# A change to a kernel

A Trainium2 kernel in raw Bass. Each change is traced through the code before it is run; then its result is given, and at the end why.

## The inputs

From the reference program:

~~~python
D_MODEL = 1024
BATCH = 1
SEQ = 2048
DEPTH = 1
HEAD_DIM = 64
NA_HEADS = 8
SWA_HEADS = 8
SWA_KV_HEADS = 2
A_WIDTH = NA_HEADS * HEAD_DIM
B_WIDTH = SWA_HEADS * HEAD_DIM
B_KV_WIDTH = SWA_KV_HEADS * HEAD_DIM
MIX_WIDTH = A_WIDTH + B_WIDTH
IN_WIDTH = 3 * A_WIDTH + B_WIDTH + 2 * B_KV_WIDTH
GRID_W = 64
NA_ROWS_MAX = 8
NA_COLS = 16
NA_QROWS = 2
NA_QCOLS = 16
NA_HCOLS = NA_COLS + NA_QCOLS
SWA_WINDOW = 128
SWA_BLOCK = 128
ROPE_THETA = 500000.0
ROPE_DIM = HEAD_DIM // 4
D_FF = -(-8 * D_MODEL // (3 * 256)) * 256
RMS_EPS = 1e-6
NEG_INF = -1e30
kernel_name = "hybrid_natten_swa_sink_encoder_block"
_drawn_inputs = setup_inputs
def setup_inputs(seed: int = 0) -> dict:
    key = jax.random.key(seed)
    ks = jax.random.split(key, 14)
    f32 = jnp.float32
    def nrm(k, shape, scale):
        return jax.random.normal(k, shape, f32) * scale
    def gain(k, shape):
        return 1.0 + 0.05 * jax.random.normal(k, shape, f32)
    return {
        "x": jax.random.normal(ks[0], (BATCH, SEQ, D_MODEL), f32),
        "g_norm_mix": gain(ks[1], (DEPTH, D_MODEL)),
        "w_in": nrm(ks[2], (DEPTH, D_MODEL, IN_WIDTH), D_MODEL ** -0.5),
        "na_rpb": nrm(ks[3], (DEPTH, NA_HEADS, 2 * NA_ROWS_MAX - 1, 2 * NA_COLS - 1), 0.2),
        "swa_sink": nrm(ks[4], (DEPTH, SWA_HEADS), 0.5),
        "g_out_na": gain(ks[5], (DEPTH, A_WIDTH)),
        "g_out_swa": gain(ks[6], (DEPTH, B_WIDTH)),
        "w_out": nrm(ks[7], (DEPTH, MIX_WIDTH, D_MODEL), MIX_WIDTH ** -0.5),
        "g_norm_ffn": gain(ks[8], (DEPTH, D_MODEL)),
        "w_gate": nrm(ks[9], (DEPTH, D_MODEL, D_FF), D_MODEL ** -0.5),
        "w_up": nrm(ks[10], (DEPTH, D_MODEL, D_FF), D_MODEL ** -0.5),
        "w_down": nrm(ks[11], (DEPTH, D_FF, D_MODEL), D_FF ** -0.5),
        "g_final": gain(ks[12], (D_MODEL,)),
    }
def setup_inputs(seed=0):
    import zlib
    import numpy as np
    out = dict(_drawn_inputs(seed))
    spreads = {}
    factors = {'swa_sink': 8.0}
    for name, (base, spread) in spreads.items():
        noise = np.random.default_rng([zlib.crc32(name.encode()), seed]).standard_normal(out[name].shape)
        drawn = base * np.exp(spread * noise) if base else spread * noise
        out[name] = __import__('jax').numpy.asarray(drawn.astype(out[name].dtype))
    for name, factor in factors.items():
        out[name] = (out[name] * factor).astype(out[name].dtype)
    return out
~~~

## The kernel

This version passes the check below. Parts that the changes do not touch are left out, as marked.

~~~python
# ... lines 1 to 3 stand in the diff
from concourse import mybir
ALU = mybir.AluOpType
ACT = mybir.ActivationFunctionType
F32 = mybir.dt.float32
F32R = mybir.dt.float32r
P = 128
BANK = 512
D = 1024
S = 2048
HD = 64
GW = 64
NAH, SWH, SWKV = 8, 8, 2
AW = NAH * HD
KT = D // P
NT = S // P
HS = S // 2
HT = NT // 2
FF = 2816
EPS = 1e-6
SCALE = HD ** -0.5
HEADS = 2 * NAH + SWH + SWKV
ROPE = HD // 4
HALF = ROPE // 2
MASKED = 1e30
ROWS_REL, COLS_REL = 16, 48
BIAS_COLS = 1280
PAD_R, PAD_C = 23, 63
def project_phase(nc, x, g_mix, w_in, rpb, cos2, sin2, ident_in, zeros_in, qk_dram,
                  v_near_dram, v_win_dram, pad_dram, rel_dram, near_mask_in, near_pool):
    with ExitStack() as ctx:
        def sb(name, shape, dt=F32):
            return ctx.enter_context(nc.sbuf_tensor(name, shape, dt))
        def sem(name):
            return nc.alloc_semaphore(name)
        XS, RAW = 3, 4
        xn = sb("x_normed", [P, D])
        gmix = sb("g_mix_rows", [P, D])
        raw = sb("w_raw", [P, RAW, 1024])
        hT_hi = sb("hT_hi", [P, KT, S], F32R)
        hT_lo = sb("hT_lo", [P, KT, S], F32R)
        w_hi = sb("w_hi", [P, KT, BANK], F32R)
        w_lo = sb("w_lo", [P, KT, BANK], F32R)
        xt = sb("x_tile", [P, XS, D])
        ident = sb("ident1", [P, P])
        out_hi = sb("stage_hi", [P, 2, BANK], F32R)
        out_lo = sb("stage_lo", [P, 2, BANK], F32R)
        cosb = sb("cos_rows", [P, NT, ROPE])
        sinb = sb("sin_rows", [P, NT, ROPE])
        rope_c = sb("rope_c", [P, SWH, ROPE])
        rope_s = sb("rope_s", [P, SWH, ROPE])
        ssq = sb("ssq1", [P, NT])
        msq = sb("msq1", [P, NT])
        inv = sb("inv1", [P, NT])
        rstd = sb("rstd1", [P, NT])
        tok = xt
        mm = ctx.enter_context(nc.psum_tensor("proj_psum", [P, 4, BANK], F32))
        tp = ctx.enter_context(nc.psum_tensor("turn_psum", [P, 2, 2 * BANK], F32))
        x_in = [sem(f"x_in{i}") for i in range(XS)]
        w_arrived = [sem(f"w_arrived{i}") for i in range(RAW)]
        const_in, rope_in = sem("const_in1"), sem("rope_in")
        squared, mean_done, inv_done = sem("squared"), sem("mean_done"), sem("inv_done")
        rstd_done, normed, turned = sem("rstd_done"), sem("normed"), sem("turned")
        h_hi_done, h_lo_done = sem("h_hi_done"), sem("h_lo_done")
        w_hi_done, w_lo_done = sem("w_hi_done"), sem("w_lo_done")
        proj_done, panel_read = sem("proj_done"), sem("panel_read")
        res_hi, res_lo = sem("res_hi"), sem("res_lo")
        tok_done, rope_step, roped, tok_turned = sem("tok_done"), sem("rope_step"), sem("roped"), sem("tok_turned")
        stored = [sem(f"stored{i}") for i in range(2)]
        v_stored = [sem(f"v_stored{i}") for i in range(2)]
        v_stored_by_pool = [sem(f"v_stored_by_pool{i}") for i in range(2)]
        table_made, near_in = sem("table_made"), sem("near_in")
        ones_set, table_loaded = sem("ones_set"), sem("table_loaded")
        slices = [(p, slice(0, KT), slice(g * P, (g + 1) * P)) for p in (0, 1) for g in range(4)]
        slices += [(p, slice(2 * i, 2 * i + 2), slice(0, BANK)) for p in (2, 3) for i in range(4)]
        slices += [(4, slice(4 * i, 4 * i + 4), slice(0, 256)) for i in range(2)]
        w_view = w_in.rearrange("(k p) n -> p k n", p=P)
        x_view = x.rearrange("(t p) d -> t p d", p=P)
        rel, mask, _ = near_pool
        near_parts = [(rel[:, e, :], rel_dram[e]) for e in range(2)]
        near_parts += [(mask[:, ck, c:c + BIAS_COLS // 2], near_mask_in[:, ck, c:c + BIAS_COLS // 2])
# ... lines 84 to 187 left out
        def _(pool):
# ... lines 189 to 201 left out
            for h in range(NAH):
                for qr in range(8):
                    src = bass.AP(pad_dram.tensor, (h * PAD_R + 7 - qr) * PAD_C + 15,
# ... lines 205 to 214 left out
        def _(act):
# ... lines 216 to 220 left out
            act.dma_start(gmix[:], g_mix.broadcast_to([P, D])).then_inc(const_in, 16)
            load_x(1)
            load_x(2)
            def turn_hi(t):
                act.wait_ge(turned, t + 1)
                nc.scalar.copy(hT_hi[:, :, t * P:(t + 1) * P],
# ... lines 227 to 239 left out
            def split_hi(n):
                wait_panel(act, n)
                act.wait_ge(w_arrived[n % RAW], 16 * (n // RAW + 1))
                nc.scalar.copy(w_part(w_hi, n), raw_of(n)).then_inc(w_hi_done, 1)
            def turn_tok_hi(t):
# ... lines 245 to 247 left out
                nc.scalar.copy(out_hi[:, m % 2, 0:w], tp[:, t % 2, 0:w]).then_inc(res_hi, 1)
# ... lines 249 to 275 left out
        def _(dve):
# ... lines 277 to 281 left out
            def normed_tile(n):
                dve.wait_ge(squared, n + 1)
                nc.vector.tensor_scalar(msq[:, n:n + 1], ssq[:, n:n + 1], 1.0 / D, EPS,
                                        ALU.mult, ALU.add).then_inc(mean_done, 1)
# ... lines 286 to 290 left out
                nc.vector.scalar_tensor_tensor(out=xn[:], in0=xt[:, n % XS, :], scalar=rstd[:, n:n + 1],
                                               in1=gmix[:], op0=ALU.mult, op1=ALU.mult).then_inc(normed, 1)
# ... lines 293 to 301 left out
            def rope(t):
                heads, tt, done = (SWH, t % NT, 3 * (t - NT)) if t < 2 * NT else (SWKV, t % NT, 3 * (t - NT))
                v = tok[:, t % 2, 0:heads * HD].rearrange("p (h d) -> p h d", d=HD)
                cos = cosb[:, tt:tt + 1, :].broadcast_to([P, heads, ROPE])
                sin = sinb[:, tt:tt + 1, :].broadcast_to([P, heads, ROPE])
                dve.wait_ge(tok_done, t + 1)
                nc.vector.tensor_tensor(rope_c[:, 0:heads, :], v[:, :, 0:ROPE], cos, ALU.mult).then_inc(rope_step, 1)
                nc.vector.tensor_tensor(rope_s[:, 0:heads, 0:HALF], v[:, :, HALF:ROPE], sin[:, :, 0:HALF],
                                        ALU.mult).then_inc(rope_step, 1)
                nc.vector.tensor_tensor(rope_s[:, 0:heads, HALF:ROPE], v[:, :, 0:HALF], sin[:, :, HALF:ROPE],
                                        ALU.mult).then_inc(rope_step, 1)
# ... lines 313 to 328 left out
            for m in range(QK_STEPS):
# ... lines 330 to 332 left out
                else:
                    low = nc.vector.scalar_tensor_tensor(out=staged(out_lo, m), in0=result(m), scalar=-SCALE,
                                                         in1=staged(out_hi, m), op0=ALU.mult, op1=ALU.subtract)
# ... lines 336 to 393 left out
                    pe.wait_ge(w_lo_done, 8 + 4 * (p - 2) + (k // 2 if p < 4 else k // 4) + 1)
                    pe.matmul(mm[:, m % 4, 0:w], hT_hi[:, k, toks], w_hi[:, k, 0:w], start=(k == 0), stop=False)
                    pe.matmul(mm[:, m % 4, 0:w], hT_hi[:, k, toks], w_lo[:, k, 0:w], start=False, stop=False)
                    last = pe.matmul(mm[:, m % 4, 0:w], hT_lo[:, k, toks], w_hi[:, k, 0:w], start=False,
                                     stop=(k == KT - 1))
                    if k % 2 and k < KT - 1 and t % NT == NT - 1:
                        last.then_inc(panel_read, 1)
                last.then_inc(proj_done, 1)
                if t > NT:
                    turn_tok(t - 1)
            turn_tok(3 * NT - 1)
class Tiles:
    def __init__(self, near):
        self.near = near
        self.unit = 256 if near else 128
        self.portions = [(0, 1), (1, 3), (3, 5), (5, 8)] if near else [(0, 2), (2, 6), (6, 10), (10, 16)]
    def chunks(self, t):
        if self.near:
            return key_rows(t // 4)[1] // 4
        return 2 if t in (0, NT - 1) else 3
    def new_portions(self, t):
        def last(t):
            end = sum(key_rows(t // 4)) // 4 if self.near else min(t + 2, NT)
            return next(i for i, (lo, hi) in enumerate(self.portions) if end <= hi)
        return range(0 if t == 0 else last(t - 1) + 1, last(t) + 1)
    def keys(self, ap, t):
        if self.near:
            (r0, rows), c0 = key_rows(t // 4), key_col(t % 4)
            return ap.rearrange("p (r c) -> p r c", c=GW)[:, r0:r0 + rows, c0:c0 + 32]
        k0 = max(t - 1, 0) * P
        return ap[:, k0:k0 + self.chunks(t) * P]
    def value_chunk(self, t, j):
        if self.near:
            return (key_rows(t // 4)[0] // 4 + j) * 4 + t % 4
        return max(t - 1, 0) + j
    def score_cols(self, t):
        n = self.chunks(t) * P
        if self.near:
            return 0, 0, n
        if t == 0:
            return 1 + P, 1 + P, 2 + 3 * P
        return (1, 0, 1 + n) if t == NT - 1 else (1, 1, 2 + n)
def attention_phase(nc, qk_dram, v_near_dram, v_win_dram, rel_dram, win_mask_in, sink_in, ident_in,
                    o_dram, near_pool, w_pool, w_out, g_na, g_swa):
    NEAR, WIN = Tiles(True), Tiles(False)
    ROUNDS, NEAR_ROUNDS, UNITS = 8, 4, 2 * NT
    TURN_LAG, PV_LAG, NORM_LAG = 5, 7, 2
    OUT_LAG = PV_LAG + 1
    SC_BUFS, SN_BUFS, PT_BANKS, PT_BUFS, O_BANKS = 4, 8, 2, 4, 2
    W = 3 * P + 2
    ROW_KINDS = ((0, 12, 4, 1), (384, 16, 0, 3), (896, 12, 0, 4))
    with ExitStack() as ctx:
        def sb(n, shape, dt=F32):
            return ctx.enter_context(nc.sbuf_tensor(f"att_{n}", shape, dt))
        def sem(n):
            return nc.alloc_semaphore(f"att_{n}")
        q_st = sb("q_stack", [P, 2, S], F32R)
        k_st = sb("k_stack", [P, 2, 2, S], F32R)
        v_sb = sb("values", [P, 32, P])
        ident = sb("ident", [P, P])
        sn = sb("neg_scores", [P, SN_BUFS, BANK])
        pr = sb("probs", [P, SN_BUFS, BANK])
        pt = sb("probs_turned", [P, PT_BUFS, 4 * P])
        o_st = sb("o_stage", [P, 2, BANK])
        negmax = sb("negmax", [P, SN_BUFS])
        total = sb("total", [P, SN_BUFS])
        rtotal = sb("rtotal", [P, SN_BUFS])
        win_mask = sb("win_mask", [P, 3 * P])
        sinks = sb("sinks", [P, SWH])
        w_raw = sb("w_out_raw", [P, 2, D])
        gcol = sb("g_out", [P, KT])
        rel, mask, bias = near_pool
        sc = ctx.enter_context(nc.psum_tensor("att_scores", [P, 4, BANK], F32))
        tp = ctx.enter_context(nc.psum_tensor("att_turned", [P, 2, BANK], F32))
        op = ctx.enter_context(nc.psum_tensor("att_out", [P, 2, BANK], F32))
        q_in = [sem(f"q_in{b}") for b in range(4)]
        k_in = [sem(f"k_in{b}") for b in range(4)]
        v_in = [sem(f"v_in{b}") for b in range(4)]
        ident_arrived, win_in, rel_in = sem("ident_in"), sem("win_in"), sem("rel_in")
        bias_made, sinks_negated = sem("bias_made"), sem("sinks_negated")
# ... lines 474 to 480 stand in the diff
        o_stored = [sem(f"o_stored{i}") for i in range(2)]
        def stream(eng, stages):
            deepest = max(lag for lag, _ in stages)
            def step(kind, next_kind, r, s, first=False, last=False):
                for lag, stage in stages:
                    u = s - lag
                    if (first and u < 0) or (last and u >= UNITS):
                        continue
                    stage(kind if u < UNITS else next_kind, r + u // UNITS, u % UNITS)
            def body(kind, next_kind, r, last=False):
                for s in range(deepest, UNITS + deepest):
                    step(kind, next_kind, r, s, last=last)
            for s in range(deepest):
                step(NEAR, NEAR, 0, s, first=True)
            with eng.Fori(0, NEAR_ROUNDS - 1) as r:
                body(NEAR, NEAR, r)
            body(NEAR, WIN, NEAR_ROUNDS - 1)
            with eng.Fori(NEAR_ROUNDS, ROUNDS - 1) as r:
                body(WIN, WIN, r)
            body(WIN, WIN, ROUNDS - 1, last=True)
        block = ctx.enter_context(nc.Block())
        def f32(ap):
            return ap.bitcast(F32)
        @block.sync
        def _(sp):
            heads = qk_dram.rearrange("l (h d) s -> l d h s", d=HD)
            def load_q(kind, r, b):
                qs = slice(b * BANK, (b + 1) * BANK)
                pair = bass.ds(2 * r, 2) if kind.near else bass.ds(2 * NAH - NEAR_ROUNDS + r, 2, SWH // SWKV)
                for part in range(2):
                    sp.dma_start(f32(q_st[part * HD:(part + 1) * HD, :, qs]), heads[part, :, pair, qs]) \
                        .then_inc(q_in[b], 16)
            def load_k(kind, r, b):
                lo, hi = kind.portions[b]
                ks = slice(lo * kind.unit, hi * kind.unit)
                pair = bass.ds(NAH + 2 * r, 2) if kind.near else slice(2 * NAH + SWH, HEADS)
                for part in range(2):
                    for twice in range(2):
                        sp.dma_start(f32(k_st[twice * HD:(twice + 1) * HD, :, part, ks]), heads[part, :, pair, ks]) \
                            .then_inc(k_in[b], 16)
            def load_v(kind, r, b):
                lo, hi = kind.portions[b]
                if kind.near:
                    sp.dma_start(v_sb[:, 4 * lo:4 * hi, :],
                                 v_near_dram[lo:hi, :, :, bass.ds(r * P, P)].rearrange("g w p f -> p (g w) f")) \
                        .then_inc(v_in[b], 16)
                else:
                    sp.dma_start(v_sb[:, lo:hi, :], v_win_dram[lo * P:hi * P, :].rearrange("(c p) f -> p c f", p=P)) \
                        .then_inc(v_in[b], 16)
            def load_rel(r):
                sp.dma_start(rel[:], rel_dram[bass.ds(2 * r, 2)].rearrange("h p f -> p h f")).then_inc(rel_in, 16)
            def store(r, b):
                sp.wait_ge(o_copied, O_BANKS + 4 * r + b + 1)
                sp.dma_start(o_dram[bass.ds(r * P, P), b * BANK:(b + 1) * BANK], o_st[:, b % 2, :]) \
                    .then_inc(o_stored[b % 2], 16)
            def advance(kind, r):
                load_keys = kind.near or isinstance(r, int)
                for b in range(4):
                    sp.wait_ge(scored, UNITS * r + 8 * (b + 1))
                    load_q(kind, r + 1, b)
                    if load_keys:
                        load_k(kind, r + 1, b)
                        sp.wait_ge(pv_done, PT_BUFS // 2 + NT * r + 4 * (b + 1))
                        load_v(kind, r + 1, b)
                    store(r, b)
            load_q(NEAR, 0, 0)
            load_k(NEAR, 0, 0)
            load_k(NEAR, 0, 1)
            sp.dma_start(ident[:], ident_in).then_inc(ident_arrived, 16)
            load_v(NEAR, 0, 0)
            load_v(NEAR, 0, 1)
            load_q(NEAR, 0, 1)
            for b in range(2, 4):
                load_q(NEAR, 0, b)
                load_k(NEAR, 0, b)
                load_v(NEAR, 0, b)
            sp.dma_start(win_mask[:], win_mask_in).then_inc(win_in, 16)
            sp.dma_start(sinks[:], sink_in.broadcast_to([P, SWH])).then_inc(win_in, 16)
            with sp.Fori(0, NEAR_ROUNDS - 1) as r:
                sp.wait_ge(bias_made, 3 * r + 3)
                load_rel(r + 1)
                advance(NEAR, r)
            advance(WIN, NEAR_ROUNDS - 1)
            with sp.Fori(NEAR_ROUNDS, ROUNDS - 1) as r:
                advance(WIN, r)
            for b in range(4):
                store(ROUNDS - 1, b)
            for i in range(2):
                sp.wait_ge(o_stored[i], 16 * (2 * ROUNDS + 1))
        @block.gpsimd
        def _(pool):
            def make_bias(r):
                pool.wait_ge(rel_in, 16 * r + 16)
                for kind, (at, rows, j0, freed) in enumerate(ROW_KINDS):
                    pool.wait_ge(shifted, UNITS * r + 8 * freed)
                    for e in range(2):
                        for ck, c0 in enumerate((16, 8, 0)):
                            out = bias[:, e, ck, at:at + rows * 32].rearrange("p (r c) -> p r c", c=32)
                            m = mask[:, ck, at:at + rows * 32].rearrange("p (r c) -> p r c", c=32)
                            b = rel[:, e, :].rearrange("p (j c) -> p j c", c=COLS_REL)[:, j0:j0 + rows, c0:c0 + 32]
                            last = nc.gpsimd.tensor_tensor(out, m, b, ALU.subtract)
                    last.then_inc(bias_made, 1)
            def load_w(k):
                if k < 4:
                    pool.dma_start(w_raw[:, k % 2, :], w_out[k * P:(k + 1) * P, :]).then_inc(w_in[k % 2], 32)
                    return
                for e in range(2):
                    r0 = AW + (k - 4 + 4 * e) * HD
                    pool.dma_start(w_raw[e * HD:(e + 1) * HD, k % 2, :], w_out[r0:r0 + HD, :]) \
                        .then_inc(w_in[k % 2], 16)
            pool.sem_inc(rel_in, 16)
            with pool.Fori(0, NEAR_ROUNDS) as r:
                make_bias(r)
            with nc.allow_non_contiguous_dma(reason="gains, one for each partition"):
                pool.dma_start(gcol[:, 0:4], g_na.rearrange("a (k p) -> p (a k)", p=P)).then_inc(gains_in, 16)
                for e in range(2):
                    pool.dma_start(gcol[e * HD:(e + 1) * HD, 4:8],
                                   g_swa[:, e * 4 * HD:(e + 1) * 4 * HD].rearrange("a (k p) -> p (a k)", p=HD)) \
                        .then_inc(gains_in, 16)
            load_w(0)
            load_w(1)
            pool.wait_ge(gains_in, 48)
            def wait_units(step):
                pool.wait_ge(shifted, UNITS * (NEAR_ROUNDS + 1) + 5 * step)
            for k in range(KT):
                raw, w_hi, w_lo = w_raw[:, k % 2, :], w_pool[:, k, :], w_pool[:, KT + k, :]
                pool.wait_ge(w_in[k % 2], 32 * (k // 2 + 1))
                wait_units(3 * k)
                nc.gpsimd.tensor_scalar(raw, raw, gcol[:, k:k + 1], None, ALU.mult).then_inc(w_scaled, 1)
                pool.wait_ge(w_scaled, k + 1)
                wait_units(3 * k + 1)
                nc.gpsimd.tensor_copy(w_hi, raw).then_inc(w_hi_done, 1)
                pool.wait_ge(w_hi_done, k + 1)
                wait_units(3 * k + 2)
                nc.gpsimd.tensor_tensor(w_lo, raw, w_hi, ALU.subtract).then_inc(w_lo_done, 1)
                if k + 2 < KT:
                    pool.wait_ge(w_lo_done, k + 1)
                    load_w(k + 2)
        @block.scalar
        def _(act):
            def exp(kind, r, u):
                i, t = u % SN_BUFS, u // 2
                _, lo, hi = kind.score_cols(t)
                act.wait_ge(shifted, UNITS * (r + 1) + u + 1)
# ... lines 625 to 636 stand in the diff
                e, i, t = u % 2, u % SN_BUFS, u // 2
                n = kind.chunks(t) * P
                c0, _, _ = kind.score_cols(t)
                dve.wait_ge(exped, UNITS * r + u + 1)
                if kind.near:
                    if u % 8 == 0 and t // 4 != 2:
                        dve.wait_ge(bias_made, 3 * r + {0: 1, 1: 2, 3: 3}[t // 4])
                    b, cb = t // 4, t % 4
# ... lines 645 to 659 stand in the diff
                dve.sem_inc(may_shift, 1)
                nc.vector.tensor_tensor_reduce(sn[:, i, c0:c0 + n], sc[:, u % SC_BUFS, 0:n], add, 1.0, start,
                                               ALU.add, ALU.min, negmax[:, i:i + 1]).then_inc(shifted, 1)
            def invert(kind, r, u):
                i = u % SN_BUFS
                dve.wait_ge(exped, SN_BUFS + UNITS * r + u + 1)
                nc.vector.reciprocal(rtotal[:, i:i + 1], total[:, i:i + 1]).then_inc(summed, 1)
            def normalise(kind, r, u):
                i, t = u % SN_BUFS, u // 2
                n = kind.chunks(t) * P
                c0, _, _ = kind.score_cols(t)
                dve.wait_ge(summed, UNITS * r + u + 1)
                nc.vector.tensor_scalar(pr[:, i, c0:c0 + n], pr[:, i, c0:c0 + n], rtotal[:, i:i + 1], None,
                                        ALU.mult).then_inc(probs_done, 1)
            def results(kind, r, u):
                if u % 8 != 7:
                    return
                b = u // 8
                dve.wait_ge(pv_done, PT_BUFS // 2 + NT * r + 4 * (b + 1))
                dve.wait_ge(o_stored[b % 2], 16 * (2 * r + b // 2 + 1))
                dst, src = o_st[:, b % 2, :], op[:, b % 2, :]
                if kind.near:
                    dst = dst.rearrange("p (r t c) -> p r t c", t=4, c=16)
                    src = src.rearrange("p (t r c) -> p r t c", t=4, c=16)
                nc.vector.tensor_copy(dst, src).then_inc(o_copied, 1)
            dve.sem_inc(exped, SN_BUFS)
            dve.sem_inc(shifted, UNITS)
# ... lines 687 to 692 stand in the diff
            def score(kind, r, u):
                e, t = u % 2, u // 2
                b, n = t // 4, kind.chunks(t) * P
                if e == 0:
                    if t % 4 == 0:
                        pe.wait_ge(q_in[b], 32 * (r + 1))
                    for i in kind.new_portions(t):
                        pe.wait_ge(k_in[i], 64 * (r + 1) if kind.near else 64 * (NEAR_ROUNDS + 1))
                pe.wait_ge(shifted, UNITS * (r + 1) - SC_BUFS + u + 1)
                q, out = q_st[:, e, t * P:(t + 1) * P], sc[:, u % SC_BUFS, 0:n]
                pe.matmul(out, q, kind.keys(k_st[:, e, 0, :], t), start=True, stop=False)
                pe.matmul(out, q, kind.keys(k_st[:, e, 1, :], t), start=False, stop=True).then_inc(scored, 1)
            def turn(kind, r, u):
                i, t = u % SN_BUFS, u // 2
                c0, _, _ = kind.score_cols(t)
                if u == 0 and isinstance(r, int) and r == 0:
                    pe.wait_ge(ident_arrived, 16)
                pe.wait_ge(probs_done, UNITS * r + u + 1)
                pe.wait_ge(pt_copied, UNITS * r + u + 1)
                for j in range(kind.chunks(t)):
                    last = pe.transpose(tp[:, u % 2, j * P:(j + 1) * P], pr[:, i, c0 + j * P:c0 + (j + 1) * P],
                                        ident[:])
                last.then_inc(p_turned, 1)
            def values(kind, r, u):
                if u % 2 == 0:
                    return
                t = u // 2
                b, n = t // 4, kind.chunks(t)
                for i in kind.new_portions(t):
                    pe.wait_ge(v_in[i], 16 * (r + 1) if kind.near else 16 * (NEAR_ROUNDS + 1))
                pe.wait_ge(pt_copied, PT_BANKS + UNITS * r + u + 1)
                if t % 4 == 0:
                    pe.wait_ge(o_copied, 4 * r + b + 1)
                for j in range(n):
                    v = v_sb[:, kind.value_chunk(t, j), :]
                    for e in range(2):
                        h = slice(e * HD, (e + 1) * HD)
                        last = pe.matmul(op[h, b % 2, t % 4 * P:(t % 4 + 1) * P], v[:, h],
                                         pt[:, (u - 1 + e) % PT_BUFS, j * P:(j + 1) * P],
                                         start=(j == 0), stop=(j == n - 1))
                last.then_inc(pv_done, 1)
            pe.sem_inc(p_turned, SN_BUFS)
            pe.sem_inc(pt_copied, PT_BANKS)
            pe.sem_inc(pv_done, PT_BUFS // 2)
            stream(pe, [(0, score), (TURN_LAG, turn), (PV_LAG, values)])
PAIRS = FF // P // 2
SEVEN = 7
BANK_OF = (0, 1, 0, 2, 0, 2, 0)
class FeedMap:
    RING, GATE, ACTS, A12, DOWN_RAW, DOWN_SUMS, UP = 0, 28672, 36864, 51200, 53248, 61440, 67584
    TOP, SUMS, RAW = 211968, 203776, 187392
    TURNS = 7
    def __init__(self, nc):
        self.nc = nc
        self.h = [self.at(f"ff_h{o}", self.RAW - 16384 * (o + 1), [P, 2, 4 * BANK], F32R) for o in range(SEVEN)]
        self.raw = self.at("ff_raw", self.RAW, [P, 2, KT, 2 * P])
        self.sums = self.at("ff_sums", self.SUMS, [P, 2, 2, 4, P])
        self.ring = self.at("ff_ring", self.RING, [P, self.TURNS, 2, 4, P], F32R)
        self.gate = self.at("ff_gate", self.GATE, [P, 4, BANK])
        self.acts = self.at("ff_acts", self.ACTS, [P, 4, SEVEN, P])
        self.a12 = self.at("ff_a12", self.A12, [P, BANK])
        self.down_raw = self.at("ff_down_raw", self.DOWN_RAW, [P, 2, D])
        self.up = self.at("ff_up", self.UP, [P, 2, 4, P])
        self.down_sums = self.at("ff_down_sums", self.DOWN_SUMS, [P, 3, BANK])
        homes = [self.RAW - 12288 * (o + 1) for o in range(SEVEN)] + [21760]
        self.d = [self.at(f"ff_d{i}", off, [P, 2, 3, BANK], F32R) for i, off in enumerate(homes)]
        self.gfin = self.at("ff_g_final", homes[4], [P, D])
        self.squares = self.at("ff_squares", homes[4] + 4096, [P, D])
        self.a = [self.at(f"ff_a{i}", off, [P, 2, 3, SEVEN, P], F32R) for i, off in ((0, self.RAW), (1, self.RING))]
        self.x1 = [self.at(f"ff_x1_{p}", 34048 + 8192 * i, [P, 2, D]) for p, i in enumerate((3, 5, 6, 7, 4, 2, 0, 1))]
        self.stats = [self.at(f"ff_{n}", 21504 + 64 * i, [P, NT]) for i, n in enumerate(("ssq", "mean", "inv", "rstd"))]
    def at(self, name, offset, shape, dt=F32):
        with ExitStack() as early:
            if offset:
                early.enter_context(self.nc.sbuf_tensor(f"{name}_before", [P, offset // 4], F32))
            return early.enter_context(self.nc.sbuf_tensor(name, shape, dt))
def mix_phase(nc, x, w_pool, g_ffn, w_gate, w_up, ident_in, ones_in, o_dram, x1_dram, h_dram, ff):
    with ExitStack() as ctx:
        def sb(name, shape, dt=F32):
            return ctx.enter_context(nc.sbuf_tensor(f"mix_{name}", shape, dt))
        def sem(name):
            return nc.alloc_semaphore(f"mix_{name}")
# ... lines 775 to 807 left out
        def _(sp):
# ... lines 809 to 831 left out
            sp.dma_start(gffn[:], g_ffn.broadcast_to([P, D])).then_inc(const_in, 16)
# ... lines 833 to 856 left out
        def _(act):
            def take_tile(t):
# ... lines 859 to 861 left out
                nc.scalar.copy(o_hi[:, t % 2], ot[:, t % 2]).then_inc(o_split_hi, 1)
# ... lines 863 to 875 left out
            def turn_copy(t):
                act.wait_ge(turned, t + 1)
                if t % 2 == 0:
                    if t >= 2:
                        act.wait_ge(h_stored, 16 * (t // 2))
                    nc.scalar.copy(hs[:, 0:2], tp[:].rearrange("p (o c) -> p o c", o=2)).then_inc(copied, 1)
                else:
                    nc.scalar.copy(hs[:, 5], tp[:, BANK:2 * BANK]).then_inc(copied, 1)
            def h_hi(o):
                act.wait_ge(h_in[o], 16)
                nc.scalar.copy(ff.h[o][:, 0], ff.h[o][:, 1].bitcast(F32)).then_inc(h_hi_done, 1)
# ... lines 887 to 903 left out
        def _(dve):
# ... lines 905 to 913 left out
            def o_means(t):
                dve.wait_ge(o_stat, t + 1)
                nc.vector.tensor_scalar(oms[:, t, :], st[:, 0:4:2], 1.0 / AW, EPS, ALU.mult, ALU.add) \
# ... lines 917 to 919 left out
            def add(t, i):
# ... lines 921 to 928 left out
                nc.vector.scalar_tensor_tensor(out=dst, in0=mm[:, i, :], scalar=orms[:, t, g:g + 1], in1=dst,
                                               op0=ALU.mult, op1=ALU.add).then_inc(added, 1)
            def norm(t):
                dve.wait_ge(squared, t + 1)
                nc.vector.tensor_scalar(msq[:, t:t + 1], ssq[:, t:t + 1], 1.0 / D, EPS, ALU.mult, ALU.add) \
# ... lines 934 to 937 left out
                nc.vector.scalar_tensor_tensor(out=xn[:], in0=x_of(t), scalar=rstd[:, t:t + 1], in1=gffn[:],
                                               op0=ALU.mult, op1=ALU.mult).then_inc(normed, 1)
# ... lines 940 to 1025 left out
def feed_phase(nc, w_gate, w_up, w_down, g_final, x1_dram, h_dram, act_dram, down_dram, ff, out):
# ... lines 1027 to 1033 left out
    with ExitStack() as ctx:
        def sem(name):
            return nc.alloc_semaphore(f"ff_{name}")
# ... lines 1037 to 1088 left out
        def _(sp):
# ... lines 1090 to 1187 left out
            for e in range(LAST + 1):
# ... lines 1189 to 1205 left out
                if e == 3 * ROWS:
                    sp.wait_ge(down_prod, COUNT[(e - 1, 6)])
                    sp.dma_start(ff.gfin[:], g_final.broadcast_to([P, D])).then_inc(const_in, 16)
# ... lines 1209 to 1253 left out
        def _(act):
            def w_hi(m):
# ... lines 1256 to 1264 left out
                nc.scalar.copy(ff.ring[:, m % TURNS, 0], weight_of(m)).then_inc(w_hi_done, 1)
            def h_hi(b, o):
                act.wait_ge(h_in[o], 16 * (b + 1))
                nc.scalar.copy(ff.h[o][:, 0], ff.h[o][:, 1].bitcast(F32)).then_inc(h_hi_done, 1)
            def d_hi(c, k):
                n, g, to = size_of(ROWS * c), SEVEN * c + k, d_buffer(c, USE[k])
                act.wait_ge(d_in[g % len(ff.d)], 16 * (g // len(ff.d) + 1))
                nc.scalar.copy(to[:, 0, 0:n], to[:, 1, 0:n].bitcast(F32)).then_inc(d_hi_done, 1)
            def a_hi(e, g):
# ... lines 1274 to 1276 left out
                nc.scalar.copy(part[:, 0, 0:n, lo:hi], part[:, 1, 0:n, lo:hi].bitcast(F32)).then_inc(a_hi_done, 1)
            def evacuate(n):
                s, j, w = place(n)
                if j in (0, 2, 3):
# ... lines 1281 to 1286 left out
                    nc.scalar.copy(first_of(w, j), quarters(bank_of(w, j))).then_inc(copied, 1)
# ... lines 1288 to 1354 left out
        def _(dve):
# ... lines 1356 to 1398 left out
            def gated(s, j):
# ... lines 1400 to 1405 left out
                nc.vector.tensor_tensor(to, up, quarters(ff.gate[:, {1: 0, 4: 3, 5: 1}[j]]), ALU.mult).then_inc(act_done, 1)
            def last_gated(s):
                dve.wait_ge(prod_done, at(s, 6, 1))
                dve.wait_ge(silu_done, 4 * s + 3)
                nc.vector.tensor_tensor(acts_of(1), quarters(bank_of(1, 6)), quarters(ff.gate[:, 2]), ALU.mult) \
# ... lines 1411 to 1423 left out
            for w in range(2):
                for side in range(2):
                    dve.sem_inc(raw_in[w][side], 16)
            for o in range(3):
                dve.sem_inc(h_in[o], 16)
            dve.sem_inc(h_hi_done, 3)
            dve.sem_inc(h_lo_done, 3)
# ... lines 1431 to 1480 left out
            def inverse(e, i):
# ... lines 1482 to 1484 left out
                nc.vector.tensor_scalar(msq[:, ts], ssq[:, ts], 1.0 / D, EPS, ALU.mult, ALU.add).then_inc(mean_done, 1)
                dve.wait_ge(mean_done, t + 1)
                nc.vector.reciprocal(inv[:, ts], msq[:, ts]).then_inc(inv_done, 1)
            def scale(e, i):
                x, t = ff.x1[e % ROWS][:, i], 2 * (e % ROWS) + i
                dve.wait_ge(rstd_done, t + 1)
                nc.vector.scalar_tensor_tensor(out=x, in0=x, scalar=rstd[:, t:t + 1], in1=ff.gfin[:], op0=ALU.mult,
                                               op1=ALU.mult).then_inc(normed, 1)
# ... lines 1493 to 1615 left out
def kernel(x, g_norm_mix, w_in, na_rpb, swa_sink, g_out_na, g_out_swa, w_out, g_norm_ffn, w_gate,
           w_up, w_down, g_final):
    import concourse.bacc as _bacc
    from concourse.bass_utils import run_bass_kernel_spmd as _run
# ... lines 1620 to 1668 left out
~~~

## The check

Each version is built for the chip and then run in the instruction-level simulator with its race detector on. The run must end, and the outputs must be finite and agree with the reference within bounds. A version can fail by a data race, a semaphore race, a deadlock, NaN or inf, wrong values, a read of memory that it has not written, or a refusal by the build. The simulator fills memory that was never written with NaN and refuses most reads of bytes that still belong to an earlier tile.

## Change 1, to the kernel above

~~~diff
--- before.py
+++ after.py
@@ -1,3 +1,4 @@
+from collections import namedtuple
 from contextlib import ExitStack
 import numpy as np
 import concourse.bass as bass
@@ -474,7 +475,7 @@
         w_in, gains_in = [sem(f"w_out_in{i}") for i in range(2)], sem("gains_in")
         w_scaled, w_hi_done, w_lo_done = sem("w_scaled"), sem("w_hi_done"), sem("w_lo_done")
         scored, shifted, exped = sem("scored"), sem("shifted"), sem("exped")
-        sink_set, may_shift = sem("sink_set"), sem("may_shift")
+        sink_set, may_shift, may_set = sem("sink_set"), sem("may_shift"), sem("may_set")
         summed, probs_done = sem("summed"), sem("probs_done")
         p_turned, pt_copied = sem("p_turned"), sem("pt_copied")
         pv_done, o_copied = sem("pv_done"), sem("o_copied")
@@ -625,12 +626,25 @@
                 act.wait_ge(p_turned, UNITS * r + u + 1)
                 nc.scalar.activation(pr[:, i, lo:hi], sn[:, i, lo:hi], ACT.Exp, bias=negmax[:, i:i + 1],
                                      scale=-1.0, accum_out=total[:, i:i + 1]).then_inc(exped, 1)
+            def set_sinks(kind, r, u):
+                if u < UNITS - SN_BUFS or (isinstance(r, int) and (r < NEAR_ROUNDS - 1 or r == ROUNDS - 1)):
+                    return
+                if kind.near and not isinstance(r, int):
+                    return
+                i = u % SN_BUFS
+                if isinstance(r, int) and kind.near and u == UNITS - SN_BUFS:
+                    act.wait_ge(sinks_negated, 1)
+                act.wait_ge(exped, SN_BUFS + UNITS * r + u + 1)
+                act.sem_inc(may_set, 1)
+                nc.scalar.copy(sn[:, i, 0:W:W - 1],
+                               sinks[:, bass.ds(r + 1 - NEAR_ROUNDS + 4 * (u % 2), 1)].broadcast_to([P, 2])) \
+                    .then_inc(sink_set, 1)
             def copy_turned(kind, r, u):
                 n = kind.chunks(u // 2) * P
                 act.wait_ge(p_turned, SN_BUFS + UNITS * r + u + 1)
                 act.wait_ge(pv_done, PT_BUFS // 2 + NT * r + u // 2 - 1)
                 nc.scalar.copy(pt[:, u % PT_BUFS, 0:n], tp[:, u % 2, 0:n]).then_inc(pt_copied, 1)
-            stream(act, [(TURN_LAG, copy_turned), (0, exp)])
+            stream(act, [(TURN_LAG, copy_turned), (1, set_sinks), (0, exp)])
         @block.vector
         def _(dve):
             def shift(kind, r, u):
@@ -645,15 +659,7 @@
                     at, ck = {0: 0, 1: 384, 2: 384, 3: 896}[b], {0: 0, 1: 1, 2: 1, 3: 2}[cb]
                     add, start = bias[:, e, ck, at:at + n], 3.0e38
                 else:
-                    if isinstance(r, int) and r == NEAR_ROUNDS and u == 0:
-                        dve.wait_ge(win_in, 32)
-                        nc.vector.tensor_scalar(sinks[:], sinks[:], -1.0, None, ALU.mult).then_inc(sinks_negated, 1)
-                        dve.wait_ge(sinks_negated, 1)
                     if u < SN_BUFS:
-                        dve.sem_inc(may_shift, 1)
-                        nc.vector.tensor_copy(sn[:, i, 0:W:W - 1],
-                                              sinks[:, bass.ds(r - NEAR_ROUNDS + 4 * e, 1)].broadcast_to([P, 2])) \
-                            .then_inc(sink_set, 1)
                         dve.wait_ge(sink_set, SN_BUFS * (r - NEAR_ROUNDS) + u + 1)
                     add, start = win_mask[:, c0 - 1:c0 - 1 + n], sn[:, i, 0:1]
                 dve.wait_ge(scored, UNITS * r + u + 1)
@@ -687,6 +693,8 @@
             dve.sem_inc(o_copied, O_BANKS)
             for i in range(2):
                 dve.sem_inc(o_stored[i], 16)
+            dve.wait_ge(win_in, 32)
+            nc.vector.tensor_scalar(sinks[:], sinks[:], -1.0, None, ALU.mult).then_inc(sinks_negated, 1)
             stream(dve, [(NORM_LAG, invert), (0, shift), (NORM_LAG, normalise), (OUT_LAG, results)])
         @block.tensor
         def _(pe):
~~~

### Trace

1. The diff, hunk by hunk.
- Adds `from collections import namedtuple`, which no printed line uses.
- Allocates one more semaphore, `may_set`.
- Adds ACT stage `set_sinks`: reads `sinks`, writes columns 0 and W-1 of `sn[:, i]`, waits on `sinks_negated` and `exped`, increments `may_set` and `sink_set`. It enters the ACT stream at lag 1, between `copy_turned` (lag 5) and `exp` (lag 0).
- Removes from DVE's `shift` the `win_in` wait, the negation, the `sinks_negated` wait, one `may_shift` increment and the copy into `sn`. The `sink_set` wait stays.
- Places the `win_in` wait and the negation ahead of DVE's `stream`.

2. Does `set_sinks` run for exactly the right units? In `stream`, `deepest` on ACT stays 5, so a body runs s = 5..36, and lag 1 gives u = 4..35. Units 32..35 become round r+1, u = 0..3, and return because u < 24. The prologue gives only u = 0..3 of round 0, which return too. In the near loop r is a register and `kind.near` holds, so it returns. `body(NEAR, WIN, 3)` passes r = 3 as an int: neither `r < 3` nor `r == 7`, so u = 24..31 run at s = 25..32. The window loop has r = 4, 5, 6 and runs u = 24..31 in each. Round 7 is an int and returns. That makes 4 × 8 = 32 sets, for rounds 4, 5, 6 and 7.

3. Do slot and head agree with the removed copy? For u = 24..31, `i = u % 8` gives 0..7, the slots of u = 0..7 in the next round, and u % 2 has the same parity as the consumer's e. The old index was `r - NEAR_ROUNDS + 4 * e` for consuming round r; the new one is `r + 1 - NEAR_ROUNDS + 4 * (u % 2)` from the round before. At r = 3 it gives 0 and 4; at r = 6 it gives 3 and 7, inside `sinks` [P, 8]. W = 386, so `0:W:W - 1` is columns 0 and 385, matching a source broadcast to [P, 2].

4. Does the count on `sink_set` match? Round 3's sets bring it to 1..8. `shift` (4, u) waits for 8·0 + u + 1, which is 1..8. Round 5 waits for 9..16, made by round 4's sets, and round 7 waits for 25..32. ACT alone increments it, in order, so each wait value has one meaning.

5. Could a set overwrite a slot still in use? Unit 24 is the last user of slot 0 in its round, and 31 of slot 7. `act.wait_ge(exped, SN_BUFS + UNITS * r + u + 1)` counts the initial 8 from `dve.sem_inc(exped, SN_BUFS)`; for r = 3, u = 24 it is 129, exactly the completion of `exp(3, 24)`. That `exp` had waited on `shifted` for `shift(3, 24)`, the last DVE instruction to write the slot, and in window rounds the one that reads its column 0 as `start`. In a near round column 385 may hold a score, also consumed by then. `normalise` touches `pr` and `invert` touches `total`. All old accesses are finished.

6. Could the new values be read early, or destroyed? `shift(4, 0)` waits for `sink_set` 1 before reading `sn[:, 0, 0:1]`. It writes columns 129..384; a middle tile writes 1..384; the last tile writes 1..256. None touches 0 or 385, so one set serves all four uses of the slot in a round.
`exp(4, 0)` reads 129..385, including a column that ACT itself wrote. Queue order alone is no proof here, but the chain is complete: set, `sink_set`, DVE `shift`, `shifted`, `exp`. Later units of the slot follow the same chain through earlier shifts.

7. Who writes `sinks` before ACT reads it? The two DMAs for `win_mask` and `sinks` each add 16 to `win_in`, so 32 means both landed in full; the Trainium skill's DMA page says only the full increment shows the data has landed. DVE then negates in place and increments `sinks_negated` on that instruction. ACT waits for 1 when r = 3, u = 24, ahead of every other set, and remains past it afterwards. Since DVE has waited for `win_in`, its later reads of `win_mask` are also covered. The negation happens once, so the stored sign is still -sink, as `exp` with `scale=-1.0` needs.

8. Can the early DVE wait hang the start? The sync engine issues the two loads before its first loop, and none of the calls ahead of them (`load_q`, `load_k`, `load_v`, `ident`) waits on compute. DVE's own initial increments of `exped`, `shifted`, `o_copied` and `o_stored` precede the new wait. DVE starts later; no cycle forms.

9. Can ACT and DVE block each other at the round edge? `shift(4, 7)` at DVE step 39 needs `set_sinks(3, 31)` at ACT step 32. Ahead of that on ACT is `copy_turned` for u = 27, which needs `normalise` 27, issued by DVE at step 29. For `shift(4, 0)` at DVE step 32, ACT step 25 needs `copy_turned` 20 and so `normalise` 20 at DVE step 22. Its `pv_done` condition, NT·r + u//2 + 1 after the initial 2 is taken in, concerns older units still. `set_sinks` waits otherwise only on ACT's own preceding `exp`. DVE is always past what ACT needs.

10. Are the new operands legal? The ACT copy is fp32 SBUF to SBUF at 4-byte-aligned elements, with one partition step in dim 0, a step of 385 inside the row and a repeated source. The offset comes from ACT's own loop register, because `stream` opens `eng.Fori` on `act`. The Trainium skill's ScalarE page lists a plain copy among the engine's operations. `may_set` and `may_shift` have no printed waiter, so the lost and added increments change no condition. The full semaphore total cannot be formed, since later phases' declarations are left out; the growth is one.

11. Weighing: the riskiest access is ACT's write into `sn` columns 0 and 385 while the rounds overlap. It is closed behind by the `exped` wait at 8 + 32r + u + 1, and ahead by the retained `dve.wait_ge(sink_set, ...)`. Indices, counts and sign agree with the former copy, and no cycle was found. What remains is small doubt about the dynamic operand on ACT and the unseen semaphore total. The forecast is a pass.

Verdict before the run: it passes the check (chance of passing: 91 in 100).

### Result

The version passed the check. It also gave the right result on a Trainium2 chip.

## Why change 1 passed

A near version failed with a data race:

~~~text
RaceCondition: Single-core race (core 0)
WRITE(att_neg_scores) without proper synchronization with prior op READ(att_neg_scores) which is Activation instruction #429, but this WRITE is only synchronized with Activation instructions through #425.
Prior Instruction I-5457 : ACT Activation wait:S[att_p_turned]>=121 out=[dt.float32@att_probs_set:[[4096, 128], [1, 384]], dt.float32@att_total_set:[[8, 128], [1, 1]]] in=[dt.float32@att_neg_scores_set:[[4096, 128], [1, 384]], dt.float32@att_negmax_set:[[8, 128], [1, 1]], -1, 0] func=ActivationFunctionType.Exp  update:S[att_exped]++1
[cut]
~~~

From that version to this one:

~~~diff
--- before.py
+++ after.py
@@ -476,5 +476,5 @@
         w_scaled, w_hi_done, w_lo_done = sem("w_scaled"), sem("w_hi_done"), sem("w_lo_done")
         scored, shifted, exped = sem("scored"), sem("shifted"), sem("exped")
-        sink_set, may_shift = sem("sink_set"), sem("may_shift")
+        sink_set, may_shift, may_set = sem("sink_set"), sem("may_shift"), sem("may_set")
         summed, probs_done = sem("summed"), sem("probs_done")
         p_turned, pt_copied = sem("p_turned"), sem("pt_copied")
@@ -635,4 +635,6 @@
                 if isinstance(r, int) and kind.near and u == UNITS - SN_BUFS:
                     act.wait_ge(sinks_negated, 1)
+                act.wait_ge(exped, SN_BUFS + UNITS * r + u + 1)
+                act.sem_inc(may_set, 1)
                 nc.scalar.copy(sn[:, i, 0:W:W - 1],
                                sinks[:, bass.ds(r + 1 - NEAR_ROUNDS + 4 * (u % 2), 1)].broadcast_to([P, 2])) \
@@ -643,5 +645,5 @@
                 act.wait_ge(pv_done, PT_BUFS // 2 + NT * r + u // 2 - 1)
                 nc.scalar.copy(pt[:, u % PT_BUFS, 0:n], tp[:, u % 2, 0:n]).then_inc(pt_copied, 1)
-            stream(act, [(TURN_LAG, copy_turned), (0, exp), (0, set_sinks)])
+            stream(act, [(TURN_LAG, copy_turned), (1, set_sinks), (0, exp)])
         @block.vector
         def _(dve):
~~~

The easiest place to break is `set_sinks` writing columns 0 and 385 of a slot that `exp` on the same engine has just read. `exp(3, 24)` reads slot 0, columns 0 to 383, so column 0 is shared.

The line that keeps it right is `act.wait_ge(exped, SN_BUFS + UNITS * r + u + 1)`. For r = 3, u = 24 it waits for 129, the initial 8 plus the completion of the 121st `exp`.

The near version lacked that wait. Its message names the read I-5457, an `Exp` waiting on `att_p_turned` >= 121 and reading `[1, 384]`. `UNITS * r + u + 1` gives 121 for r = 3, u = 24, the first unit that is followed by a set. The message gives no id for the write, but it is the sink copy of that unit: the slot's next writer after it, `shift(4, 0)`, follows an `invert` that waits for `exp(3, 30)`.

"Only through #425" fits. At two ACT instructions a step, #429 is `exp(3, 24)` and #425 is `exp(3, 22)`, the one DVE's `invert` waits for before `shift(3, 24)`.

The rule comes from the message: issue order on ACT does not order a later write after an earlier read, so a completion wait or an explicit drain is needed. Ahead, the retained `sink_set` wait holds `shift` until the set is done. The near version on a chip was not run.

The trace in hindsight. The forecast was right. Step 5 decided it: it recomputed the threshold 129 and tied it to completion of `exp(3, 24)`. Step 6 closed the other direction through `sink_set`, and steps 2 to 4 hold on recount (32 sets, slots 0 to 7).

Step 9 is false in "waits otherwise only on ACT's own preceding `exp`": at r = 3, u = 24 it also waits for `sinks_negated` to reach 1. That is harmless, since DVE increments it ahead of its `stream`.

Step 11's doubts, the dynamic operand on ACT and the unseen semaphore total, are settled by the build and the chip run.

To carry over. When a write moves to the engine that also reads the buffer, check for a wait on that reader's completion semaphore with the exact count, because queue position alone did not satisfy the race detector here.
